# A change to a kernel

A Trainium2 kernel in Tile. Each change is traced through the code before it is run; then its result is given, and at the end why.

## The reference

~~~python
import jax, jax.numpy as jnp
from jax import lax
import numpy as np
D_MODEL = 1024
BATCH = 1
SEQ = 1024
DEPTH = 1
SB_HEADS = 8
SB_HEAD_DIM = 64
SB_WIDTH = SB_HEADS * SB_HEAD_DIM
Q_BLOCK = 128
CONV_GROUPS = 8
CONV_GROUP_DIM = 64
CONV_WIDTH = CONV_GROUPS * CONV_GROUP_DIM
CONV_KSIZE = 3
N_BRANCHES = 2
N_GROUPS = 4
EXPERTS_PER_GROUP = 8
N_EXPERTS = N_GROUPS * EXPERTS_PER_GROUP
TOP_K_IN_GROUP = 2
D_EXPERT = 256
NORM_EPS = 1e-6
IN_SIZES = (SB_WIDTH, SB_WIDTH, SB_WIDTH, CONV_WIDTH, CONV_WIDTH, CONV_WIDTH, D_MODEL, D_MODEL)
IN_PROJ_WIDTH = sum(IN_SIZES)
IN_SPLITS = tuple(int(s) for s in np.cumsum(IN_SIZES)[:-1])
kernel_name = "hybrid_stickbreak_shortconv_hmoe"
def rms_norm(x, g):
    xf = x.astype(jnp.float32)
    y = xf * lax.rsqrt(jnp.mean(xf * xf, axis=-1, keepdims=True) + NORM_EPS)
    return (y * g.astype(jnp.float32)).astype(x.dtype)
def stick_breaking_attention(q, k, v):
    B, H, S, dh = q.shape
    n_blocks = S // Q_BLOCK
    scale = SB_HEAD_DIM ** -0.5
    kf = k.astype(jnp.float32)
    vf = v.astype(jnp.float32)
    key_pos = jnp.arange(S)
    def one_block(i):
        start = i * Q_BLOCK
        qb = lax.dynamic_slice_in_dim(q, start, Q_BLOCK, axis=2).astype(jnp.float32)
        z = jnp.einsum('bhqd,bhkd->bhqk', qb, kf) * scale
        q_pos = start + jnp.arange(Q_BLOCK)
        mask = key_pos[None, :] < q_pos[:, None]
        neg_log_1m_beta = jnp.where(mask, jax.nn.softplus(z), 0.0)
        tail = lax.cumsum(neg_log_1m_beta, axis=3, reverse=True) - neg_log_1m_beta
        a = jnp.where(mask, jnp.exp(jax.nn.log_sigmoid(z) - tail), 0.0)
        return jnp.einsum('bhqk,bhkd->bhqd', a, vf)
    out = lax.map(one_block, jnp.arange(n_blocks))
    out = jnp.transpose(out, (1, 0, 3, 2, 4)).reshape(B, S, H * dh)
    return out.astype(q.dtype)
def short_conv_mixer(b_gate, c_gate, u, conv_w):
    S = u.shape[1]
    cu = c_gate * u
    cu_pad = jnp.pad(cu, ((0, 0), (CONV_KSIZE - 1, 0), (0, 0)))
    y = conv_w[0] * cu_pad[:, 0:S]
    for j in range(1, CONV_KSIZE):
        y = y + conv_w[j] * cu_pad[:, j:j + S]
    return b_gate * y
def hierarchical_moe(h, w_rg, b_rg, w_re, b_re, w_gate, w_up, w_down):
    N = h.shape[0]
    hf = h.astype(jnp.float32)
    g_logits = hf @ w_rg.astype(jnp.float32) + b_rg.astype(jnp.float32)
    g_prob = jax.nn.softmax(g_logits, axis=-1)
    _, g_idx = lax.top_k(g_logits, 1)
    g_w = jnp.take_along_axis(g_prob, g_idx, axis=-1)
    e_logits = (hf @ w_re.astype(jnp.float32) + b_re.astype(jnp.float32)).reshape(N, N_GROUPS, EXPERTS_PER_GROUP)
    e_in_group = jnp.take_along_axis(e_logits, g_idx[:, :, None], axis=1)[:, 0]
    top_v, top_i = lax.top_k(e_in_group, TOP_K_IN_GROUP)
    top_w = jax.nn.softmax(top_v, axis=-1)
    within = jnp.sum(jax.nn.one_hot(top_i, EXPERTS_PER_GROUP, dtype=jnp.float32) * top_w[..., None], axis=1)
    combine = (jax.nn.one_hot(g_idx[:, 0], N_GROUPS, dtype=jnp.float32)[:, :, None]
               * within[:, None, :] * g_w[:, :, None]).astype(h.dtype)
    y = jnp.zeros_like(h)
    for g in range(N_GROUPS):
        sl = slice(g * EXPERTS_PER_GROUP, (g + 1) * EXPERTS_PER_GROUP)
        act = jax.nn.silu(jnp.einsum('nd,edf->nef', h, w_gate[sl])) * jnp.einsum('nd,edf->nef', h, w_up[sl])
        act = act * combine[:, g, :, None]
        y = y + jnp.einsum('nef,efd->nd', act, w_down[sl])
    return y
def setup_inputs(seed: int = 0) -> dict:
    key = jax.random.key(seed)
    ks = jax.random.split(key, 20)
    f32 = jnp.float32
    nrm = lambda k, shape, fan_in: jax.random.normal(k, shape, f32) * (fan_in ** -0.5)
    gain = lambda k, shape: 1.0 + 0.05 * jax.random.normal(k, shape, f32)
    return {
        "x": jax.random.normal(ks[0], (BATCH, SEQ, D_MODEL), f32),
        "norm_mix_g": gain(ks[1], (DEPTH, D_MODEL)),
        "w_in": nrm(ks[2], (DEPTH, D_MODEL, IN_PROJ_WIDTH), D_MODEL),
        "q_norm_g": gain(ks[3], (DEPTH, SB_HEAD_DIM)),
        "k_norm_g": gain(ks[4], (DEPTH, SB_HEAD_DIM)),
        "conv_w": nrm(ks[5], (DEPTH, CONV_KSIZE, CONV_WIDTH), CONV_KSIZE),
        "w_sb_branch": nrm(ks[6], (DEPTH, SB_WIDTH, D_MODEL), SB_WIDTH),
        "w_conv_branch": nrm(ks[7], (DEPTH, CONV_WIDTH, D_MODEL), CONV_WIDTH),
        "w_out": nrm(ks[8], (DEPTH, D_MODEL, D_MODEL), D_MODEL),
        "norm_ffn_g": gain(ks[9], (DEPTH, D_MODEL)),
        "w_router_group": nrm(ks[10], (DEPTH, D_MODEL, N_GROUPS), D_MODEL),
        "b_router_group": 0.01 * jax.random.normal(ks[11], (DEPTH, N_GROUPS), f32),
        "w_router_expert": nrm(ks[12], (DEPTH, D_MODEL, N_EXPERTS), D_MODEL),
        "b_router_expert": 0.01 * jax.random.normal(ks[13], (DEPTH, N_EXPERTS), f32),
        "w_gate_e": nrm(ks[14], (DEPTH, N_EXPERTS, D_MODEL, D_EXPERT), D_MODEL),
        "w_up_e": nrm(ks[15], (DEPTH, N_EXPERTS, D_MODEL, D_EXPERT), D_MODEL),
        "w_down_e": nrm(ks[16], (DEPTH, N_EXPERTS, D_EXPERT, D_MODEL), D_EXPERT),
    }
def reference(x, norm_mix_g, w_in, q_norm_g, k_norm_g, conv_w, w_sb_branch, w_conv_branch,
              w_out, norm_ffn_g, w_router_group, b_router_group, w_router_expert,
              b_router_expert, w_gate_e, w_up_e, w_down_e):
    B, S, D = x.shape
    for l in range(DEPTH):
        h = rms_norm(x, norm_mix_g[l])
        proj = h @ w_in[l]
        q, k, v, c_b, c_c, c_u, g_a, g_b = jnp.split(proj, IN_SPLITS, axis=-1)
        q = rms_norm(q.reshape(B, S, SB_HEADS, SB_HEAD_DIM), q_norm_g[l]).transpose(0, 2, 1, 3)
        k = rms_norm(k.reshape(B, S, SB_HEADS, SB_HEAD_DIM), k_norm_g[l]).transpose(0, 2, 1, 3)
        v = v.reshape(B, S, SB_HEADS, SB_HEAD_DIM).transpose(0, 2, 1, 3)
        branch_a = stick_breaking_attention(q, k, v) @ w_sb_branch[l]
        branch_b = short_conv_mixer(c_b, c_c, c_u, conv_w[l]) @ w_conv_branch[l]
        merged = jax.nn.sigmoid(g_a) * branch_a + jax.nn.sigmoid(g_b) * branch_b
        x = x + merged @ w_out[l]
        h2 = rms_norm(x, norm_ffn_g[l]).reshape(B * S, D)
        y = hierarchical_moe(h2, w_router_group[l], b_router_group[l], w_router_expert[l],
                             b_router_expert[l], w_gate_e[l], w_up_e[l], w_down_e[l])
        x = x + y.reshape(B, S, D)
    return x
_drawn_inputs = setup_inputs
def setup_inputs(seed=0):
    import zlib
    import numpy as np
    out = dict(_drawn_inputs(seed))
    spreads = {}
    factors = {'q_norm_g': 2.741, 'k_norm_g': 3.267, 'b_router_group': 4.12, 'b_router_expert': 3.675}
    for name, (base, spread) in spreads.items():
        noise = np.random.default_rng([zlib.crc32(name.encode()), seed]).standard_normal(out[name].shape)
        drawn = base * np.exp(spread * noise) if base else spread * noise
        out[name] = __import__('jax').numpy.asarray(drawn.astype(out[name].dtype))
    for name, factor in factors.items():
        out[name] = (out[name] * factor).astype(out[name].dtype)
    return out
~~~

## The kernel

This version passes the check below. Parts that the changes do not touch are left out, as marked.

~~~python
from contextlib import ExitStack
import concourse.bass as bass
import concourse.tile as tile
from concourse import mybir
from concourse._compat import with_exitstack
import concourse._compat as _compat
def _warn_once_fixed(msg, *args, **kwargs):
    pass
_compat.warn_once_per_call_stack = _warn_once_fixed
_compat.log.warn_once_per_call_stack = _warn_once_fixed
try:
    bass.log.warn_once_per_call_stack = _warn_once_fixed
except Exception:
    pass
F32 = mybir.dt.float32
F32R = mybir.dt.float32r
BF16 = mybir.dt.bfloat16
I32 = mybir.dt.int32
AF = mybir.ActivationFunctionType
OP = mybir.AluOpType
AX = mybir.AxisListType
D = 1024
N = 1024
NH = 8
DH = 64
NE = 32
DE = 256
EPS = 1e-6
SLOTS = 96
NEG = -1.0e30
# ... lines 31 to 37 left out
):
    nc = tc.nc
    V, S, G, T, Y = nc.vector, nc.scalar, nc.gpsimd, nc.tensor, nc.sync
    ctx.enter_context(tc.manual_schedule())
    def pool(name, side="left", bufs=1, space=None):
        kw = dict(space=space) if space is not None else dict(reuse_waits="tile")
        return tc.alloc_tile_pool(name=name, bufs=bufs, side=side, **kw)
    consts = pool("consts")
    psum = pool("psum", space=bass.MemoryType.PSUM)
    dram = pool("dram", space=bass.MemoryType.DRAM)
    PS = psum.tile([128, 8, 512], F32, name="PS")
    h2d = dram.tile([N, D], F32, name="h2d")
    x2 = x.rearrange("b n d -> (b n) d")
    win = w_in[0]
    def mm(o, a, b, start, stop):
        T.matmul(o, a, b, start=start, stop=stop)
    def mm3(o, aH, aL, bH, bL, start, stop):
        mm(o, aH, bH, start, False)
        mm(o, aH, bL, False, False)
        mm(o, aL, bH, False, stop)
    def bcast_row(ap, n):
        return bass.AP(tensor=ap.tensor, offset=ap.offset, ap=[[0, 128], [1, n]])
    wp = pool("wp")
    WH = wp.tile([128, 3072], F32R, name="WH")
    WL = wp.tile([128, 3072], F32R, name="WL")
# ... lines 63 to 66 left out
    VT0 = vtp.tile([128, 8, 2, 128], F32R, name="vt0")
    hTp = pool("hT")
    hH = hTp.tile([128, 8, N], F32R, name="hH")
    hL = hTp.tile([128, 8, N], F32R, name="hL")
    xp = pool("xp", side="right")
    XT = [xp.tile([128, D], F32, name=f"x{t}") for t in range(8)]
    XN = [xp.tile([128, D], F32, name=f"xn{t}") for t in range(2)]
    xsq = xp.tile([128, D], F32, name="xsq")
    rows = consts.tile([28, 128], F32, name="rows")
    gq = consts.tile([128, 2, DH], F32, name="gq")
    Y.dma_start(XT[0], x2[0:128, :])
    Y.dma_start(rows[0:8], norm_mix_g[0].rearrange("(k p) -> k p", p=128))
    Y.dma_start(rows[8:20], conv_w[0].rearrange("j (b c) -> (j b) c", c=128))
    Y.dma_start(rows[20:28], norm_ffn_g[0].rearrange("(k p) -> k p", p=128))
    jp = xp.tile([128, 256], F32, name="jp")
    G.iota(jp, pattern=[[1, 256]], base=0, channel_multiplier=-1, allow_small_or_imprecise_dtypes=True)
    identF = consts.tile([128, 128], F32, name="identF")
    V.tensor_scalar(identF, jp[:, 0:128], 0.0, None, op0=OP.is_equal)
    cols = consts.tile([128, 28], F32, name="cols")
    T.transpose(PS[:, 7, 0:28], rows, identF[0:28, 0:28])
    V.tensor_copy(cols, PS[:, 7, 0:28])
    g1 = cols[:, 0:8]
    identR = consts.tile([128, 128], F32R, name="identR")
    identB = consts.tile([128, 128], BF16, name="identB")
    maskB = consts.tile([128, 256], BF16, name="maskB")
    beforeB = consts.tile([128, 128], BF16, name="beforeB")
    onesB = consts.tile([128, 128], BF16, name="onesB")
    gqk = consts.tile([128, DH], F32, name="gqk")
    def more_consts():
        V.tensor_copy(identR, identF)
        V.tensor_copy(identB, identF)
        V.tensor_scalar(maskB, jp, 0.0, NEG, op0=OP.is_ge, op1=OP.mult)
        V.tensor_scalar(beforeB, jp[:, 0:128], 0.0, None, op0=OP.is_gt)
        V.memset(onesB, 1.0)
        V.scalar_tensor_tensor(gqk, gq[:, 0], DH ** -0.5, gq[:, 1], op0=OP.mult, op1=OP.mult)
    def cw(j, b):
        return cols[:, 8 + 4 * j + b:9 + 4 * j + b]
    nrA = consts.tile([128, 16], F32, name="nrA")
    nrM = consts.tile([128, 16], F32, name="nrM")
    def rsqrt(y, ss, n, count, V=V):
        m, a = nrM[:, :n], nrA[:, :n]
        V.tensor_scalar(m, ss, 1.0 / count, EPS, op0=OP.mult, op1=OP.add)
        V.tensor_scalar(y.bitcast(I32), m.bitcast(I32), -0.5, float(0x5F3759DF), op0=OP.mult, op1=OP.add)
        for _ in range(3):
            V.tensor_mul(a, y, y)
            if V is G:
                V.tensor_mul(a, a, m)
                V.tensor_scalar(a, a, -0.5, 1.5, op0=OP.mult, op1=OP.add)
                V.tensor_mul(y, a, y)
            else:
                V.scalar_tensor_tensor(a, a, -0.5, m, op0=OP.mult, op1=OP.mult)
                V.scalar_tensor_tensor(y, a, 1.5, y, op0=OP.add, op1=OP.mult)
    WR = {}
    def w3_load(idx, kk, v=None):
        base, i = (0, idx) if idx < 4 else (1536, idx - 4)
        v = brp.tile([128, 1024], F32, name="br")[:, 0:768] if v is None else v
        v = v.rearrange("p (k j c) -> p k j c", k=2, j=3)
        for a in range(2):
            k = 2 * kk + a
            src = win[k * 128:(k + 1) * 128, base:base + 1536].rearrange("p (j c) -> p j c", j=3)
            Y.dma_start(v[:, a], src[:, :, i * 128:(i + 1) * 128])
        WR[idx, kk] = v
    def w3_split(idx, k):
        r = WR[idx, k // 2][:, k % 2]
        S.activation(WH3[:, k], r, AF.Copy, scale=g1[:, k:k + 1])
        V.scalar_tensor_tensor(WL3[:, k], r, g1[:, k:k + 1], WH3[:, k], op0=OP.mult, op1=OP.subtract)
        if idx and k in (1, 3):
            w3_load(idx, k // 2 + 2)
    xss = xp.tile([128, 8], F32, name="xss")
    xrs = xp.tile([128, 8], F32, name="xrs")
    def norm1s(t):
        S.activation(xsq, XT[t], AF.Square, accum_out=xss[:, t:t + 1])
        rsqrt(xrs[:, t:t + 1], xss[:, t:t + 1], 1, D, V if t == 0 else G)
    def norm1x(t):
        V.tensor_scalar(XN[t % 2], XT[t], xrs[:, t:t + 1], None, op0=OP.mult)
    def norm1b(t, n=1):
        xn = XN[t % 2]
        pb = PS[:, 2 * (t % 2):2 * (t % 2) + 2, :].rearrange("p b (k c) -> p (b k) c", c=128)
        tsl = slice(t * 128, (t + 1) * 128)
        for i in range(n):
            ks = slice(8 // n * i, 8 // n * (i + 1))
            for k in range(8 // n * i, 8 // n * (i + 1)):
                T.transpose(pb[:, k], xn[:, k * 128:(k + 1) * 128], identF)
            S.activation(hH[:, ks, tsl], pb[:, ks], AF.Copy)
            V.tensor_sub(hL[:, ks, tsl], pb[:, ks], hH[:, ks, tsl])
    FN1, FN2 = 4, 2
    LAG = 2
    PREP = [(0, 4, 6), (2, 8, 10), (8, 13, 16), (16, 20, 23), (24, 28, 31), (31, 36, 39), (41, 46, 49), (56, 61, 63)]
    ep = pool("ep")
    raw = ep.tile([128, 8, 256], F32, name="raw")
    qsq = ep.tile([128, 2, 256], F32, name="qsq")
    qss = ep.tile([128, 8, 4], F32, name="qss")
    qrs = ep.tile([128, 8, 4], F32, name="qrs")
    SETS = [ep.tile([128, 3, N], F32R, name=f"set{i}") for i in range(2)]
    VT = [VT0, ep.tile([128, 8, 2, 128], F32R, name="vt1")]
    ST = [ep.tile([128, 2, 384], F32R, name=f"st{i}") for i in range(2)]
    class Fill:
        def __init__(self):
            self.q, self.post, self.debt, self.slot = [], [], 0.0, 0
        def run(self, cost):
            self.debt += cost
            self.slot += 1
            while self.debt > 0:
                held = set()
                for i, (fn, c, blocked, kind) in enumerate(self.q):
                    if kind not in held:
                        if not blocked():
                            break
                        held.add(kind)
                    if len(held) == 2:
                        i = len(self.q)
                        break
                else:
                    i = len(self.q)
                if i == len(self.q):
                    self.debt = 0.0
                    return
                del self.q[i]
                fn()
                self.debt -= c
        def flush(self):
            todo, self.post = self.post, []
            for f in todo:
                f()
        def until(self, cond):
            while not cond():
                self.flush()
                if not cond():
                    self.run(max(0.01, 0.01 - self.debt))
    fill = Fill()
    busy = {}
    staged, wready = {}, {}
    prepped, scored, done = set(), set(), set()
    def early(since, lag):
        return since is None or fill.slot < since + lag
    def never():
        return False
    def w3_next(p, k):
        w3_split(p, k)
        wready[p, k] = fill.slot
    def qkv_mm(p, t, k, b):
        o = PS[:, b, 0:384]
        tsl = slice(t * 128, (t + 1) * 128)
        mm3(o, hH[:, k, tsl], hL[:, k, tsl], WH[:, k * 384:(k + 1) * 384],
            WL[:, k * 384:(k + 1) * 384], k == 0, k == 7)
        if t == 6 and k < 2:
            w3_load(p + 1, k)
        if t == 7:
            fill.post.append(lambda: w3_next(p + 1, k))
        if k == 7:
            busy[b] = None
            fill.post.append(lambda: qkv_out(p, t, b))
    def qkv_out(p, t, b):
        vt = VT[p % 2]
        done.add((p, t))
        o = PS[:, b, 0:384]
        busy[b] = fill.slot
        if p:
            assert (2 * p - 2, t // 2) in staged and (2 * p - 1, t // 2) in staged
        S.activation(raw[:, t], o[:, 0:256], AF.Copy)
        S.activation(qsq[:, t % 2], o[:, 0:256], AF.Square)
        pv = o[:, 256:384].rearrange("p (h d) -> p h d", h=2)
        vf = vt[:, t].rearrange("p h d -> p (h d)")
        vh = bass.AP(tensor=vf.tensor, offset=vf.offset, ap=[vf.ap[0], [192, 2], [1, 64]])
        vl = bass.AP(tensor=vf.tensor, offset=vf.offset + 64, ap=[vf.ap[0], [64, 2], [1, 64]])
        S.activation(vh, pv, AF.Copy)
        V.tensor_sub(vl, pv, vh)
        V.tensor_reduce(qss[:, t], qsq[:, t % 2].rearrange("p (g d) -> p g d", d=64), axis=AX.X, op=OP.add)
        if t % 2 == 1:
            h2_ = slice(t - 1, t + 1)
            rs = qrs[:, h2_].rearrange("p t g -> p (t g)")
            rsqrt(rs, qss[:, h2_].rearrange("p t g -> p (t g)"), 8, DH, G)
            rv = raw[:, h2_].rearrange("p t (g d) -> p (t g) d", d=64)
            G.tensor_mul(rv, rv, rs[:, :, None].to_broadcast([128, 8, 64]))
            for a in range(2):
                qv = raw[:, t - 1 + a, 0:128].rearrange("p (g d) -> p g d", d=64)
                G.tensor_mul(qv, qv, gqk[:, None, :].to_broadcast([128, 2, 64]))
    def prep_stage(h, bt):
        c = 64 * (h % 2)
        t0 = 2 * bt
        st = ST[bt % 2]
        staged[h, bt] = fill.slot
        qn = raw[:, t0:t0 + 2, c:c + 64]
        S.activation(st[:, :, 0:64], qn, AF.Copy)
        V.tensor_sub(st[:, :, 64:128], qn, st[:, :, 0:64])
        kn = raw[:, t0:t0 + 2, 128 + c:192 + c][:, :, None, :].to_broadcast([128, 2, 2, 64])
        kh = st[:, :, 128:256].rearrange("p t (u d) -> p t u d", u=2)
        kl = st[:, :, 256:384].rearrange("p t (u d) -> p t u d", u=2)
        S.activation(kh, kn, AF.Copy)
        V.tensor_sub(kl, kn, kh)
    def prep_tr(h, bt, a):
        st = ST[bt % 2]
        pb = PS[:, 7, 0:384].rearrange("p (j c) -> p j c", j=3)
        for j in range(3):
            T.transpose(pb[:, j].bitcast(F32R), st[:, a, j * 128:(j + 1) * 128], identR)
        busy[7] = None
        fill.post.append(lambda: prep_out(h, bt, a))
    def prep_out(h, bt, a):
        assert h < 2 or h - 2 in scored
        pb = PS[:, 7, 0:384].rearrange("p (j c) -> p j c", j=3)
        tsl = slice((2 * bt + a) * 128, (2 * bt + a + 1) * 128)
        S.activation(SETS[h % 2][:, :, tsl], pb, AF.Copy)
        busy[7] = fill.slot
        if a == 1:
            prepped.add((h, bt))
    def stream(p, main):
        ev = {}
        def prep_at(h, bt, i0, i1, i2):
            if 0 <= h < NH:
                ev.setdefault(i0, []).append((lambda: fill.post.append(lambda: prep_stage(h, bt)), 0.0, never, 1))
                for i, a in ((i1, 0), (i2, 1)):
                    ev.setdefault(i, []).append((lambda a=a: prep_tr(h, bt, a), 0.16,
                                                 lambda: early(busy.get(7, 0), LAG) or early(staged.get((h, bt)), LAG), 1))
        prep_at(2 * p, 3, *PREP[0])
        for bt in range(4):
            prep_at(2 * p + 1, bt, *PREP[1 + bt])
        for bt in range(3):
            prep_at(2 * p + 2, bt, *PREP[5 + bt])
        i = 0
        for it in main:
            yield from ev.pop(i, [])
            yield it
            i += 1
        for i in sorted(ev):
            yield from ev[i]
    def qkv_items(p, banks):
        for t in range(8):
            b = banks[t % len(banks)]
            for k in range(8):
                yield (lambda t=t, k=k, b=b: qkv_mm(p, t, k, b), 0.49,
                       lambda t=t, k=k, b=b: (k == 0 and early(busy.get(b, 0), 1) or t == 0 and p and early(wready.get((p, k)), 1)
                                              or p and k == 7 and not {(2 * p - 2, t // 2), (2 * p - 1, t // 2)} <= set(staged)), 0)
    def conv_items(banks):
        for n, (j, half) in enumerate((j, half) for j in (1, 2, 0) for half in range(2)):
            b = banks[n % len(banks)]
            for k in range(8):
                yield (lambda j=j, half=half, b=b, k=k: conv_mm(j, half, b, k), 0.65,
                       lambda n=n, b=b, k=k: (k == 0 and early(busy.get(b, 0), 1) or n == 0 and early(wready.get((4, k)), 1)
                                              or k == 7 and (NH - 1, min(n, 3)) not in staged), 0)
    def conv_mm(j, half, b, k):
        hs = slice(half * 512, (half + 1) * 512)
        mm3(PS[:, b, :], WH3[:, k, j, :], WL3[:, k, j, :], hH[:, k, hs], hL[:, k, hs], k == 0, k == 7)
        if k == 7:
            busy[b] = None
            fill.post.append(lambda: conv_out(j, half, b))
    def conv_out(j, half, b):
        hs = slice(half * 512, (half + 1) * 512)
        ps = PS[:, b, :]
        busy[b] = fill.slot
        rf = raw.rearrange("p t c -> p (t c)")
        cc, cu = rf[:, 0:N], rf[:, N:2 * N]
        vf = VT0.rearrange("p t h d -> p (t h d)")
        if j == 1:
            S.activation(cc[:, hs], ps, AF.Copy)
        elif j == 2:
            V.tensor_mul(cu[:, hs], cc[:, hs], ps)
            if half:
                conv_taps(V, cc, cu, 0)
        else:
            V.tensor_mul(cc[:, hs], cc[:, hs], ps)
            S.activation(vf[:, hs], cc[:, hs], AF.Copy)
            V.tensor_sub(vf[:, N + half * 512:N + (half + 1) * 512], cc[:, hs], vf[:, hs])
    def conv_taps(E, y, cu, b):
        E.tensor_scalar(y, cu, cw(2, b), None, op0=OP.mult)
        E.scalar_tensor_tensor(y[:, 1:N], cu[:, 0:N - 1], cw(1, b), y[:, 1:N], op0=OP.mult, op1=OP.add)
        E.scalar_tensor_tensor(y[:, 2:N], cu[:, 0:N - 2], cw(0, b), y[:, 2:N], op0=OP.mult, op1=OP.add)
    def att_units(h):
        us = []
        for i in range(4):
            w = [256, 512, 256, 512][i]
            cm = 1 if i >= 2 else 0
            for c in range(cm, -1, -1):
                us.append((h, i, c, w if c == cm else 512, c == cm))
        return us
    state = {"sp": 0, "n": 0}
    def s1(n, u):
        h, i, c, w, diag = u
        st = SETS[h % 2]
        z = PS[:, 0:2, 0:w]
        for j in range(2):
            t = 2 * i + j
            zj = z[:, j]
            qs = st[:, 0, t * 128:(t + 1) * 128]
            for v in range(2):
                mm(zj, qs, st[:, 1 + v, 512 * c:512 * c + w], v == 0, v == 1 and not diag)
            if diag:
                if j == 0:
                    mm(zj[:, w - 256:w], identB, maskB, False, True)
                else:
                    mm(zj[:, w - 128:w], identB, maskB[:, 0:128], False, True)
        if (i, c) == (3, 0):
            scored.add(h)
        P, B = PT[n % 2], BT[n % 3]
        S.activation(P[:, :, 0:w], z, AF.Sigmoid, scale=-1.0)
        S.activation(B[:, :, 0:w], z, AF.Sigmoid)
    def s2_scan(n, u):
        h, i, c, w, diag = u
        P = PT[n % 2]
        if diag:
            V.memset(P[:, :, w:w + 1], 1.0)
        for j in range(2):
            pr = P[:, j, 0:w][:, ::-1]
            V.tensor_tensor_scan(pr, pr, pr, 1.0 if diag else P[:, j, w:w + 1], op0=OP.mult, op1=OP.bypass)
        if c:
            V.tensor_copy(PT[(n + 1) % 2][:, :, 512:513], P[:, :, 0:1])
    def s2_mul(n, u):
        w = u[3]
        P, B = PT[n % 2], BT[n % 3]
        V.tensor_mul(B[:, :, 0:w], B[:, :, 0:w], P[:, :, 1:w + 1])
    def s3(n, u, nxt, nxt2, budget):
        h, i, c, w, diag = u
        B = BT[n % 3]
        vt = VT[(h // 2) % 2]
        av = PS[:, 6, 0:256]
        hl = []
        for sp in range(w // 256):
            tr = 4 + state["sp"] % 2
            ahl = AHL[state["sp"] % 3]
            state["sp"] += 1
            for sj in range(2):
                for j in range(2):
                    T.transpose(PS[:, tr, (sj * 2 + j) * 128:(sj * 2 + j + 1) * 128],
                                B[:, j, (sp * 2 + sj) * 128:(sp * 2 + sj + 1) * 128], identF)
            S.activation(ahl[:, 0], PS[:, tr], AF.Copy)
            hl.append((tr, ahl))
        tr, ahl = hl[0]
        V.tensor_sub(ahl[:, 1], PS[:, tr], ahl[:, 0])
        fill.run(budget / 3)
        if nxt2:
            s1(n + 2, nxt2)
        if nxt:
            s2_scan(n + 1, nxt)
        for tr, ahl in hl[1:]:
            V.tensor_sub(ahl[:, 1], PS[:, tr], ahl[:, 0])
        if nxt:
            s2_mul(n + 1, nxt)
        fill.flush()
        fill.run(budget / 3)
        for sp, (tr, ahl) in enumerate(hl):
            for sj in range(2):
                s = 4 * c + 2 * sp + sj
                for v in range(2):
                    mm(av, vt[:, s, h % 2, :], ahl[:, v, sj * 256:(sj + 1) * 256],
                       diag and sp == 0 and sj == 0 and v == 0,
                       c == 0 and sp == w // 256 - 1 and sj == 1 and v == 1)
        if c == 0:
            m = slice(64 * (h % 2), 64 * (h % 2) + 64)
            o = slice(64 - 64 * (h % 2), 128 - 64 * (h % 2))
            S.activation(AVT[m], av[o], AF.Copy)
            V.tensor_add(attF[m, h // 2, i * 256:(i + 1) * 256], av[m], AVT[m])
        fill.flush()
        fill.run(budget / 3)
    def load_x1(t):
        Y.dma_start(XT[t], x2[t * 128:(t + 1) * 128, :])
    rawf = raw.rearrange("p t c -> p (t c)")
    w3_load(0, 0)
    w3_load(0, 1)
    load_x1(1)
    w3_load(0, 2, rawf[:, 0:768])
    w3_load(0, 3, rawf[:, 768:1536])
    load_x1(2)
    for a, g in enumerate((q_norm_g, k_norm_g)):
        Y.dma_start(gq[:, a], bcast_row(g, DH))
    for t in range(3, 8):
        load_x1(t)
    norm1s(0)
    norm1x(0)
    for k in range(4):
        w3_split(0, k)
    norm1s(1)
    norm1b(0, 2)
    for k in range(4, 8):
        w3_split(0, k)
    norm1s(2)
    fill.q += stream(-1, qkv_items(0, [4, 5, 6]))
    def fill_n(n):
        n = len(fill.q) - n
        while len(fill.q) > n:
            fill.run(max(0.01, 0.01 - fill.debt))
    norm1x(1)
    for t in range(8):
        fill_n(4 if t == 0 else 2)
        if t + 1 < 8:
            norm1b(t + 1)
        if t + 3 < 8:
            norm1s(t + 3)
        if t == 0:
            more_consts()
        fill_n(4)
        if t + 2 < 8:
            norm1x(t + 2)
        if t < 7:
            fill.until(lambda: (0, t) in done)
    xp.release()
    attp = pool("attF", side="right")
    attF = attp.tile([128, 4, N], F32, name="attF")
    ap = pool("ap")
    PT = [ap.tile([128, 2, 516], F32, name=f"pt{i}") for i in range(2)]
    BT = [ap.tile([128, 2, 512], F32, name=f"bt{i}") for i in range(3)]
    AHL = [ap.tile([128, 2, 512], F32R, name=f"ahl{i}") for i in range(3)]
    AVT = ap.tile([128, 256], F32, name="avt")
    UN = []
    for h in range(NH):
        UN += att_units(h)
    cost = {256: 0.55, 512: 1.0}
    per_pair = 2 * sum(cost[u[3]] for u in att_units(0))
    FILL = 40.0
    def unit(n):
        return UN[n] if n < len(UN) else None
    fill.q += stream(0, qkv_items(1, [2, 3]))
    fill.until(lambda: {(0, 0), (0, 1)} <= prepped)
    s1(0, UN[0])
    s1(1, UN[1])
    fill.flush()
    fill_n(FN1)
    s2_scan(0, UN[0])
    s2_mul(0, UN[0])
    fill.flush()
    fill_n(FN2)
    for n, u in enumerate(UN):
        h = u[0]
        if n and h % 2 == 0 and UN[n - 1][0] != h:
            p = h // 2
            fill.q += stream(p, qkv_items(p + 1, [2, 3]) if p < 3 else conv_items([2, 3]))
        nx2 = unit(n + 2)
        if nx2:
            fill.until(lambda: all((nx2[0], bt) in prepped for bt in range(nx2[1] + 1)))
        s3(n, u, unit(n + 1), nx2, FILL * cost[u[3]] / per_pair)
    fill.until(lambda: not fill.q and not fill.post)
    ap.release()
    ep.release()
    hTq = hTp
    hlp = pool("hlp")
    aH = hlp.tile([128, 4, N], F32R, name="aH")
    aL = hlp.tile([128, 4, N], F32R, name="aL")
    c3 = hlp.tile([128, 2, 3, N], F32R, name="c3")
    v0 = VT0.rearrange("p t h d -> p (t h d)")
    cH = [v0[:, 0:N]] + [c3[:, 0, b] for b in range(3)]
    cL = [v0[:, N:2 * N]] + [c3[:, 1, b] for b in range(3)]
    class Job:
        pass
    jobs = []
    def job(src, nk, gain, mH, mL, post):
        j = Job()
        j.src, j.nk, j.gain, j.mH, j.mL, j.post = src, nk, gain, mH, mL, post
        j.slot = len(jobs) % 3
        jobs.append(j)
    def job_load(j):
        nk = j.nk
        rt = brp.tile([128, 1024], F32, name="br")
        r = rt.rearrange("p (k c) -> p k c", c=128)
        Y.dma_start(r[:, 0:nk], j.src.rearrange("(k p) c -> p k c", p=128))
        j.wH = WH[:, j.slot * 1024:(j.slot + 1) * 1024].rearrange("p (k c) -> p k c", c=128)
        j.wL = WL[:, j.slot * 1024:(j.slot + 1) * 1024].rearrange("p (k c) -> p k c", c=128)
        if j.gain:
            for k in range(nk):
                S.activation(j.wH[:, k], r[:, k], AF.Copy, scale=g1[:, k:k + 1])
                V.scalar_tensor_tensor(j.wL[:, k], r[:, k], g1[:, k:k + 1], j.wH[:, k],
                                       op0=OP.mult, op1=OP.subtract)
        else:
            S.activation(j.wH[:, 0:nk], r[:, 0:nk], AF.Copy)
            V.tensor_sub(j.wL[:, 0:nk], r[:, 0:nk], j.wH[:, 0:nk])
    def job_mm(j, pair):
        for k in range(j.nk):
            seq = ((j.wH, j.mH), (j.wH, j.mL), (j.wL, j.mH))
            for q, (w, m) in enumerate(seq):
                for half in range(2):
                    mm(PS[:, 2 * pair + half, :], w[:, k], m[k][:, half * 512:(half + 1) * 512],
                       k == 0 and q == 0, k == j.nk - 1 and q == 2)
        j.post(PS[:, 2 * pair:2 * pair + 2, :].rearrange("p b c -> p (b c)"))
    hHk = [hH[:, k] for k in range(8)]
    hLk = [hL[:, k] for k in range(8)]
    aHk = [aH[:, k] for k in range(4)]
    aLk = [aL[:, k] for k in range(4)]
    cp = pool("cp", bufs=2)
    cst = {}
    def conv_jobs(b):
        def post_c(ps):
            cst["cc"] = cp.tile([128, N], F32, name="cc")
            S.activation(cst["cc"], ps, AF.Copy)
        def post_u(ps):
            cu = cp.tile([128, N], F32, name="cu")
            V.tensor_mul(cu, cst["cc"], ps)
            conv_taps(V, cst["cc"], cu, b)
        def post_b(ps):
            y = cst["cc"]
            V.tensor_mul(y, y, ps)
            S.activation(cH[b], y, AF.Copy)
            V.tensor_sub(cL[b], y, cH[b])
        for base, post in ((2048, post_c), (2560, post_u), (1536, post_b)):
            c0 = base + b * 128
            job(win[:, c0:c0 + 128], 8, True, hHk, hLk, post)
    mst = {}
    mjobs = []
    def merge_jobs(b):
        blk = slice(b * 128, (b + 1) * 128)
        def post_gb(ps):
            S.activation(mst["mg"][:, :, b, :], ps.rearrange("p (t c) -> p t c", c=128), AF.Sigmoid)
        def post_bb(ps):
            mg = mst["mg"][:, :, b, :]
            V.tensor_mul(mg, mg, ps.rearrange("p (t c) -> p t c", c=128))
        def post_ga(ps):
            mst[b] = mst["mp"].tile([128, N], F32, name="sga")
            S.activation(mst[b], ps, AF.Sigmoid)
        def post_ba(ps):
            V.tensor_mul(mst[b], mst[b], ps)
            mg = mst["mg"][:, :, b, :]
            (G if b < 6 else V).tensor_add(mg, mg, mst[b].rearrange("p (t c) -> p t c", c=128))
# ... lines 575 to 595 left out
    OW = {}
    hHf = hH.rearrange("p k n -> p (k n)")
    hLf = hL.rearrange("p k n -> p (k n)")
    MHL = [hLf[:, i * 2048:(i + 1) * 2048].rearrange("p (v b c) -> p v b c", v=2, b=8) for i in (1, 2)]
    MHL.append(VT0.rearrange("p t h d -> p (t h d)").rearrange("p (v b c) -> p v b c", v=2, b=8))
    def out_w(k):
        r = brp.tile([128, 1024], F32, name="br")
        Y.dma_start(r, w_out[0][k * 128:(k + 1) * 128, :])
        if k < 3:
            sl = slice(1024 * ((len(jobs) + k) % 3), 1024 * ((len(jobs) + k) % 3) + 1024)
            OW[k] = (WH[:, sl], WL[:, sl])
        else:
            v = hHf[:, (k - 3) * 2048:(k - 2) * 2048] if k < 7 else hLf[:, 0:2048]
            OW[k] = (v[:, 0:1024], v[:, 1024:2048])
        S.activation(OW[k][0], r, AF.Copy)
        V.tensor_sub(OW[k][1], r, OW[k][0])
    def merged_hl(t, b0=0, b1=8):
        m = MHL[t % 3]
        S.activation(m[:, 0, b0:b1], MG[:, t, b0:b1], AF.Copy)
        V.tensor_sub(m[:, 1, b0:b1], MG[:, t, b0:b1], m[:, 0, b0:b1])
    NCJ = 9
    for n, j in enumerate(jobs):
        if n == NCJ:
            cp.release()
            mgp = pool("mgp", side="right")
            MG = mgp.tile([128, 8, 8, 128], F32, name="mg")
            mst["mg"] = MG
            mst["mp"] = pool("mp", side="right", bufs=2)
        left = len(jobs) - n
        if left > 2:
            job_load(jobs[n + 2])
# ... lines 627 to 637 left out
        elif left == 1:
            out_w(1)
            for t in range(2):
                merged_hl(t, 6, 7)
        job_mm(j, (n - len(jobs)) % 4)
    OUT_K = (3, 4, 5, 6, 0, 1, 2, 7)
    for t in range(2):
# ... lines 645 to 649 left out
    OHA = rc.tile([128, NE], F32, name="oha")
    OHB = rc.tile([128, NE], BF16, name="ohb")
    RK = rc.tile([128, 16], F32, name="rk")
    GE = rc.tile([128, 16], F32, name="ge")
    iot = rc.tile([128, 128], F32, name="iot")
    G.iota(iot, pattern=[[1, 128]], base=0, channel_multiplier=0, allow_small_or_imprecise_dtypes=True)
    iog = rc.tile([128, 4, 8], F32, name="iog")
    G.iota(iog, pattern=[[1, 4], [0, 8]], base=0, channel_multiplier=0, allow_small_or_imprecise_dtypes=True)
    tok = rc.tile([128, 8], F32, name="tok")
    G.iota(tok, pattern=[[128, 8]], base=1, channel_multiplier=1, allow_small_or_imprecise_dtypes=True)
    dumpc = rc.tile([128, 1], F32, name="dumpc")
    G.iota(dumpc, pattern=[[0, 1]], base=N + 1, channel_multiplier=1, allow_small_or_imprecise_dtypes=True)
    idx = rc.tile([128, NE], I32, name="idx")
    slw = rc.tile([128, 2, NE], F32, name="slw")
    wsl, rsl = slw[:, 0], slw[:, 1]
    TW = rc.tile([128, 16, 3], F32, name="TW")
    incl = rc.tile([128, NE], F32, name="incl")
    nxi = rc.tile([1, 1], I32, name="nxi")
# ... lines 668 to 674 left out
    CH = []
    lst = {"n": 0}
    def load_chunk(r, i, wg, wu, wd, Y=Y):
        if i < 4:
            v = r.rearrange("p (k j c) -> p k j c", k=2, j=2)
            for j, w in enumerate((wg, wu)):
                Y.dma_start(v[:, :, j], w[i * 256:(i + 1) * 256].rearrange("(k p) c -> p k c", p=128))
        else:
            Y.dma_start(r, wd[(i - 4) * 128:(i - 3) * 128])
    def load_upto(n, ring=0, Y=Y):
        while lst["n"] < min(n, len(chunks)):
            e, i = chunks[lst["n"]]
            load_chunk(CH[lst["n"] % (ring or len(chunks))], i, w_gate_e[0, e], w_up_e[0, e], w_down_e[0, e], Y)
            lst["n"] += 1
    NCA, NCB, NPRE = 6, 13, 4
    NC = NCA + 14 + NCB
    cha = pool("cha", side="right")
    CH += [cha.tile([128, 1024], F32, name=f"cha{i}") for i in range(NCA)]
    xop = pool("xop", side="right")
    XR = [xop.tile([128, D], F32, name=f"xr{i}") for i in range(4)]
    HX = [xop.tile([128, D], F32, name=f"hx{i}") for i in range(2)]
    X1T = xop.tile([128, 8, 128], F32, name="x1t")
    g2 = xop.tile([128, D], F32, name="g2")
    op = pool("op", side="right")
    sqj = op.tile([128, D], BF16, name="sqj")
    n2s = op.tile([128, 16], F32, name="n2s")
    n2r = op.tile([128, 8], F32, name="n2r")
    wr = op.tile([128, 8, 36], F32, name="wrt")
    rb = op.tile([128, 36], F32, name="rb")
    LG = [op.tile([128, 40], F32, name=f"lg{i}") for i in range(2)]
    def load_x(t):
        Y.dma_start(XR[t % 4], x2[t * 128:(t + 1) * 128, :])
# ... lines 707 to 721 left out
    def out_mm(t, k, halves=(0, 1)):
        m, (wh, wl) = MHL[t % 3], OW[k]
        for half in halves:
            hs = slice(half * 512, (half + 1) * 512)
            mm3(PS[:, 2 * (t % 2) + half, :], m[:, 0, k], m[:, 1, k], wh[:, hs], wl[:, hs],
                k == OUT_K[0], k == OUT_K[-1])
    sm = pool("sm", side="right", bufs=2)
    RNK = PS[:, 6, 64:96]
    TAB = PS[0:SLOTS, 7, 0:NE]
    TABW = PS[0:SLOTS, 5, 0:2 * NE]
    pb = PS[:, 4, :].rearrange("p (k c) -> p k c", c=128)
    st = {}
    def add_x(t, half):
        hs = slice(half * 512, (half + 1) * 512)
        xr = XR[t % 4][:, hs]
        V.tensor_add(xr, xr, PS[:, 2 * (t % 2) + half, :])
        S.activation(sqj[:, hs], xr, AF.Square, accum_out=n2s[:, 2 * t + half:2 * t + half + 1])
    def put_x(t, half):
        tsl, hs = slice(t * 128, (t + 1) * 128), slice(half * 512, (half + 1) * 512)
        G.tensor_mul(HX[t % 2][:, hs], XR[t % 4][:, hs], g2[:, hs])
        Y.dma_start(h2d[tsl, hs], HX[t % 2][:, hs])
        Y.dma_start(out[tsl, hs], XR[t % 4][:, hs])
    def norm2(t, E):
        ss = n2s[:, 2 * t:2 * t + 1]
        E.tensor_add(ss, ss, n2s[:, 2 * t + 1:2 * t + 2])
        rsqrt(n2r[:, t:t + 1], ss, 1, D, E)
    def tr_x(t, half):
        xr = XR[t % 4]
        for k in range(4):
            kk = 4 * half + k
            T.transpose(pb[:, k], xr[:, kk * 128:(kk + 1) * 128], identF)
        S.activation(X1T[:, 4 * half:4 * half + 4], pb, AF.Copy)
    def route(t):
# ... lines 755 to 760 left out
        m8 = sm.tile([128, 2, 8], F32, name="m8")
        i8 = sm.tile([128, 2, 8], mybir.dt.uint32, name="i8")
        s = sm.tile([128, 12], F32, name="s")
        pen = sm.tile([128, NE], F32, name="pen")
        OH = sm.tile([128, 2, NE], F32, name="OH")
        ohs = sm.tile([128, NE], BF16, name="ohs")
        tw = sm.tile([128, 2, 3, NE], F32, name="tw")
# ... lines 768 to 795 left out
    def rank(t):
# ... lines 797 to 802 left out
        R = sm.tile([128, 2, SLOTS], F32, name="R")
        pr = sm.tile([128, 2, NE], F32, name="pr")
# ... lines 805 to 812 left out
    def table(t):
        R, tw = st.pop(t)
        for c in range(2):
            i = 2 * t + c
            mm(TAB, R[:, c], tw[:, c, 0], i == 0, i == 15)
        for c in range(2):
            i = 2 * t + c
            mm(TABW, R[:, c], tw[:, c, 1:3].rearrange("p a e -> p (a e)"), i == 0, i == 15)
# ... lines 821 to 823 left out
    CH += [brp.tile([128, 1024], F32, name="br") for _ in range(2)]
# ... lines 825 to 827 left out
    def sched(t, n):
        for f, a in EV.get((t, n), ()):
            f(*a)
    EV = {}
    def at(t, n, f, *a):
        EV.setdefault((t, n), []).append((f, a))
    def stages(t, a, b, c, d, e):
        at(*a, tr_x, t, 0)
        at(*b, tr_x, t, 1)
        at(*c, route, t)
        at(*d, rank, t)
        at(*e, table, t)
# ... lines 840 to 844 left out
    def finish(t):
        for half in range(2):
            add_x(t, half)
        norm2(t, G)
        for half in range(2):
            put_x(t, half)
# ... lines 851 to 866 left out
    for half in range(2):
        for n, k in enumerate(OUT_K):
            out_mm(t, k, (half,))
            if n % 2:
                sched(t, 4 * half + n // 2)
            if half and n == 1:
                tr_x(7, 0)
        add_x(7, half)
# ... lines 875 to 881 left out
    t2 = sm.tile([128, NE], F32, name="t2")
# ... lines 883 to 885 left out
    ext = rc.tile([128, NE], F32, name="ext")
    cnt = rc.tile([128, NE], F32, name="cnt")
    def count_slots():
        mm(RNK, onesB, OHB, True, True)
        V.tensor_copy(cnt, RNK)
        V.memset(ext, 0.0)
        for r in range(1, (N - 1) // SLOTS + 1):
            V.scalar_tensor_tensor(ext, cnt, float(SLOTS * r), ext, op0=OP.is_gt, op1=OP.add)
        V.tensor_tensor_scan(incl, ext, ext, 0.0, op0=OP.add, op1=OP.bypass)
        V.tensor_copy(nxi, incl[0:1, NE - 1:NE])
# ... lines 896 to 899 left out
    XE = [XR[i][0:SLOTS] for i in range(3)]
    XET = [me.tile([128, 2, 8, SLOTS], F32R, name=f"xet{i}") for i in range(2)]
    YE = [XR[3][0:SLOTS], me.tile([SLOTS, D], F32, name="ye")]
    SG = [me.tile([SLOTS, DE], F32, name="sg")] * 2
    AC = [me.tile([SLOTS, DE], F32, name=f"ac{i}") for i in range(2)]
    ACT_ = [me.tile([128, 2, 2, SLOTS], F32R, name=f"act{i}") for i in range(2)]
    HW = [(WH[:, i * 1024:(i + 1) * 1024], WL[:, i * 1024:(i + 1) * 1024]) for i in range(3)]
# ... lines 907 to 909 left out
    CH += [chb.tile([128, 1024], F32, name=f"chb{i}") for i in range(NCB)]
    load_upto(NCA + 14 + NPRE, NC)
    gate = dram.tile([1, 16], F32, name="gate")
    def gather(e):
        G.indirect_dma_start(out=XE[e % 3][:, :], out_offset=None, in_=h2d[:, :],
                             in_offset=bass.IndirectOffsetOnAxis(ap=idx[0:SLOTS, e:e + 1], axis=0),
                             bounds_check=N - 1, oob_is_err=False)
    split = {}
    cst2 = {"n": 0, "h": 0}
    def split_chunk(r, key):
        wh, wl = HW[cst2["h"] % len(HW)]
        cst2["h"] += 1
        S.activation(wh, r, AF.Copy)
        V.tensor_sub(wl, r, wh)
        split[key] = (wh, wl)
    def split_upto(n):
        while cst2["n"] < min(n, len(chunks)):
            e, i = chunks[cst2["n"]]
            split_chunk(CH[cst2["n"] % NC], (e, i))
            cst2["n"] += 1
            load_upto(cst2["n"] + NC, NC)
    def expert_mm(e, i, xt, at, o):
        wh, wl = split.pop((e, i))
        if i < 4:
            for kk in range(2):
                k = 2 * i + kk
                cs = slice(kk * 512, (kk + 1) * 512)
                mm3(o, xt[:, 0, k], xt[:, 1, k], wh[:, cs], wl[:, cs], k == 0, k == 7)
        else:
            k = i - 4
            for half in range(2):
                hs = slice(half * 512, (half + 1) * 512)
                mm3(PS[0:SLOTS, 2 + half, :], at[:, 0, k], at[:, 1, k], wh[:, hs], wl[:, hs], k == 0, k == 1)
    def xT(e):
        xe = XE[e % 3]
        xt = XET[e % 2]
        for half in range(2):
            pb = PS[:, 4 + half, 0:4 * SLOTS].rearrange("p (k c) -> p k c", c=SLOTS)
            for k in range(4):
                kk = half * 4 + k
                T.transpose(pb[:, k], xe[:, kk * 128:(kk + 1) * 128], identF[0:SLOTS, 0:SLOTS])
            S.activation(xt[:, 0, half * 4:half * 4 + 4], pb, AF.Copy)
            V.tensor_sub(xt[:, 1, half * 4:half * 4 + 4], pb, xt[:, 0, half * 4:half * 4 + 4])
    pos = {"n": 0}
    def gateup(e):
        xt = XET[e % 2]
        o = PS[0:SLOTS, e % 2, :]
        for i in range(4):
            expert_mm(e, i, xt, None, o)
            pos["n"] += 1
            split_upto(pos["n"] + 3)
        sg, ac = SG[e % 2], AC[e % 2]
        S.activation(sg, o[:, 0:DE], AF.Silu, scale=rsl[0:SLOTS, e:e + 1])
        V.scalar_tensor_tensor(ac, o[:, DE:2 * DE], wsl[0:SLOTS, e:e + 1], sg, op0=OP.mult, op1=OP.mult)
    def aT(e):
        ac, at = AC[e % 2], ACT_[e % 2]
        pb = PS[:, 6, 0:2 * SLOTS].rearrange("p (k c) -> p k c", c=SLOTS)
        for k in range(2):
            T.transpose(pb[:, k], ac[:, k * 128:(k + 1) * 128], identF[0:SLOTS, 0:SLOTS])
        S.activation(at[:, 0], pb, AF.Copy)
        V.tensor_sub(at[:, 1], pb, at[:, 0])
    def down(e):
        at, ye = ACT_[e % 2], YE[e % 2]
        for k in range(2):
            expert_mm(e, 4 + k, None, at, None)
            pos["n"] += 1
            split_upto(pos["n"] + 3)
        S.activation(ye, PS[0:SLOTS, 2:4, :].rearrange("p b c -> p (b c)"), AF.Copy)
        G.indirect_dma_start(out=out[:, :], out_offset=bass.IndirectOffsetOnAxis(ap=idx[0:SLOTS, e:e + 1], axis=0),
                             in_=ye[:, :], in_offset=None, compute_op=OP.add)
# ... lines 980 to 998 left out
    ROT = [lp.tile([128, SLOTS], F32, name=f"ro{i}") for i in range(2)]
    cj = lp.tile([128, 1], F32, name="cj")
    le = lp.tile([128, 2, NE], F32, name="le")
    es = lp.tile([128, 4], F32, name="es")
    ei = lp.tile([1, 1], I32, name="ei")
    rr = lp.tile([128, 2, 16], F32, name="rr")
    ix = lp.tile([128, 1], I32, name="ix")
    wx = lp.tile([128, 5], F32, name="wx")
# ... lines 1007 to 1049 left out
_INS = ['x', 'norm_mix_g', 'w_in', 'q_norm_g', 'k_norm_g', 'conv_w', 'w_sb_branch', 'w_conv_branch',
        'w_out', 'norm_ffn_g', 'w_router_group', 'b_router_group', 'w_router_expert', 'b_router_expert',
        'w_gate_e', 'w_up_e', 'w_down_e']
def kernel(**inputs):
# ... lines 1054 to 1060 left out
    for name in _INS:
        a = _np.ascontiguousarray(inputs[name])
        arrays[f"in_{name}_dram"] = a
        args.append(nc.dram_tensor(f"in_{name}_dram", a.shape, _mybir.dt.from_np(a.dtype), kind="ExternalInput").ap())
    args.append(nc.dram_tensor("out_0_dram", (N + 128, D), _mybir.dt.float32, kind="ExternalOutput").ap())
    with _tile.TileContext(nc) as tc:
        tile_hybrid_block(tc, *args)
    r = _run(nc, [arrays], core_ids=[0])
    return r.results[0]["out_0_dram"][:N].reshape(1, N, D)
~~~

## The check

Each version is built for the chip and then run in the instruction-level simulator with its race detector on. The run must end, and the outputs must be finite and agree with the reference within bounds. A version can fail by a data race, a semaphore race, a deadlock, NaN or inf, wrong values, a read of memory that it has not written, or a refusal by the build. The simulator fills memory that was never written with NaN and refuses most reads of bytes that still belong to an earlier tile. Tile gives a tile its slot at its first write; tiles of one tag take their slots in the order in which the code first writes them, while other ready work may be reordered; a deadlock over slots is found when the kernel is built.

## Change 1, to the kernel above

~~~diff
--- before.py
+++ after.py
@@ -149,8 +149,9 @@
                 T.transpose(pb[:, k], xn[:, k * 128:(k + 1) * 128], identF)
             S.activation(hH[:, ks, tsl], pb[:, ks], AF.Copy)
             V.tensor_sub(hL[:, ks, tsl], pb[:, ks], hH[:, ks, tsl])
+        fill.clk += 0.86
     FN1, FN2 = 4, 2
-    LAG = 2
+    LAG = (1.5,2,1,1)
     PREP = [(0, 4, 6), (2, 8, 10), (8, 13, 16), (16, 20, 23), (24, 28, 31), (31, 36, 39), (41, 46, 49), (56, 61, 63)]
     ep = pool("ep")
     raw = ep.tile([128, 8, 256], F32, name="raw")
@@ -162,10 +163,9 @@
     ST = [ep.tile([128, 2, 384], F32R, name=f"st{i}") for i in range(2)]
     class Fill:
         def __init__(self):
-            self.q, self.post, self.debt, self.slot = [], [], 0.0, 0
+            self.q, self.post, self.debt, self.clk = [], [], 0.0, 0.0
         def run(self, cost):
             self.debt += cost
-            self.slot += 1
             while self.debt > 0:
                 held = set()
                 for i, (fn, c, blocked, kind) in enumerate(self.q):
@@ -184,6 +184,7 @@
                 del self.q[i]
                 fn()
                 self.debt -= c
+                self.clk += c
         def flush(self):
             todo, self.post = self.post, []
             for f in todo:
@@ -192,18 +193,21 @@
             while not cond():
                 self.flush()
                 if not cond():
+                    n = len(self.q)
                     self.run(max(0.01, 0.01 - self.debt))
+                    if len(self.q) == n:
+                        self.clk += 0.2
     fill = Fill()
     busy = {}
     staged, wready = {}, {}
     prepped, scored, done = set(), set(), set()
     def early(since, lag):
-        return since is None or fill.slot < since + lag
+        return since is None or fill.clk < since + lag
     def never():
         return False
     def w3_next(p, k):
         w3_split(p, k)
-        wready[p, k] = fill.slot
+        wready[p, k] = fill.clk
     def qkv_mm(p, t, k, b):
         o = PS[:, b, 0:384]
         tsl = slice(t * 128, (t + 1) * 128)
@@ -220,7 +224,7 @@
         vt = VT[p % 2]
         done.add((p, t))
         o = PS[:, b, 0:384]
-        busy[b] = fill.slot
+        busy[b] = fill.clk
         if p:
             assert (2 * p - 2, t // 2) in staged and (2 * p - 1, t // 2) in staged
         S.activation(raw[:, t], o[:, 0:256], AF.Copy)
@@ -245,7 +249,7 @@
         c = 64 * (h % 2)
         t0 = 2 * bt
         st = ST[bt % 2]
-        staged[h, bt] = fill.slot
+        staged[h, bt] = fill.clk
         qn = raw[:, t0:t0 + 2, c:c + 64]
         S.activation(st[:, :, 0:64], qn, AF.Copy)
         V.tensor_sub(st[:, :, 64:128], qn, st[:, :, 0:64])
@@ -266,7 +270,7 @@
         pb = PS[:, 7, 0:384].rearrange("p (j c) -> p j c", j=3)
         tsl = slice((2 * bt + a) * 128, (2 * bt + a + 1) * 128)
         S.activation(SETS[h % 2][:, :, tsl], pb, AF.Copy)
-        busy[7] = fill.slot
+        busy[7] = fill.clk
         if a == 1:
             prepped.add((h, bt))
     def stream(p, main):
@@ -276,7 +280,7 @@
                 ev.setdefault(i0, []).append((lambda: fill.post.append(lambda: prep_stage(h, bt)), 0.0, never, 1))
                 for i, a in ((i1, 0), (i2, 1)):
                     ev.setdefault(i, []).append((lambda a=a: prep_tr(h, bt, a), 0.16,
-                                                 lambda: early(busy.get(7, 0), LAG) or early(staged.get((h, bt)), LAG), 1))
+                                                 lambda: early(busy.get(7, 0), LAG[0]) or early(staged.get((h, bt)), LAG[1]), 1))
         prep_at(2 * p, 3, *PREP[0])
         for bt in range(4):
             prep_at(2 * p + 1, bt, *PREP[1 + bt])
@@ -294,14 +298,14 @@
             b = banks[t % len(banks)]
             for k in range(8):
                 yield (lambda t=t, k=k, b=b: qkv_mm(p, t, k, b), 0.49,
-                       lambda t=t, k=k, b=b: (k == 0 and early(busy.get(b, 0), 1) or t == 0 and p and early(wready.get((p, k)), 1)
+                       lambda t=t, k=k, b=b: (k == 0 and early(busy.get(b, 0), LAG[2]) or t == 0 and p and early(wready.get((p, k)), LAG[3])
                                               or p and k == 7 and not {(2 * p - 2, t // 2), (2 * p - 1, t // 2)} <= set(staged)), 0)
     def conv_items(banks):
         for n, (j, half) in enumerate((j, half) for j in (1, 2, 0) for half in range(2)):
             b = banks[n % len(banks)]
             for k in range(8):
                 yield (lambda j=j, half=half, b=b, k=k: conv_mm(j, half, b, k), 0.65,
-                       lambda n=n, b=b, k=k: (k == 0 and early(busy.get(b, 0), 1) or n == 0 and early(wready.get((4, k)), 1)
+                       lambda n=n, b=b, k=k: (k == 0 and early(busy.get(b, 0), LAG[2]) or n == 0 and early(wready.get((4, k)), LAG[3])
                                               or k == 7 and (NH - 1, min(n, 3)) not in staged), 0)
     def conv_mm(j, half, b, k):
         hs = slice(half * 512, (half + 1) * 512)
@@ -312,7 +316,7 @@
     def conv_out(j, half, b):
         hs = slice(half * 512, (half + 1) * 512)
         ps = PS[:, b, :]
-        busy[b] = fill.slot
+        busy[b] = fill.clk
         rf = raw.rearrange("p t c -> p (t c)")
         cc, cu = rf[:, 0:N], rf[:, N:2 * N]
         vf = VT0.rearrange("p t h d -> p (t h d)")
@@ -356,6 +360,7 @@
                     mm(zj[:, w - 128:w], identB, maskB[:, 0:128], False, True)
         if (i, c) == (3, 0):
             scored.add(h)
+        fill.clk += 0.85 * w / 512
         P, B = PT[n % 2], BT[n % 3]
         S.activation(P[:, :, 0:w], z, AF.Sigmoid, scale=-1.0)
         S.activation(B[:, :, 0:w], z, AF.Sigmoid)
@@ -389,6 +394,7 @@
                                 B[:, j, (sp * 2 + sj) * 128:(sp * 2 + sj + 1) * 128], identF)
             S.activation(ahl[:, 0], PS[:, tr], AF.Copy)
             hl.append((tr, ahl))
+            fill.clk += 0.43
         tr, ahl = hl[0]
         V.tensor_sub(ahl[:, 1], PS[:, tr], ahl[:, 0])
         fill.run(budget / 3)
@@ -409,6 +415,7 @@
                     mm(av, vt[:, s, h % 2, :], ahl[:, v, sj * 256:(sj + 1) * 256],
                        diag and sp == 0 and sj == 0 and v == 0,
                        c == 0 and sp == w // 256 - 1 and sj == 1 and v == 1)
+        fill.clk += 0.85 * w / 512
         if c == 0:
             m = slice(64 * (h % 2), 64 * (h % 2) + 64)
             o = slice(64 - 64 * (h % 2), 128 - 64 * (h % 2))
@@ -442,7 +449,11 @@
     def fill_n(n):
         n = len(fill.q) - n
         while len(fill.q) > n:
+            m = len(fill.q)
             fill.run(max(0.01, 0.01 - fill.debt))
+            if len(fill.q) == m:
+                fill.flush()
+                fill.clk += 0.2
     norm1x(1)
     for t in range(8):
         fill_n(4 if t == 0 else 2)
@@ -470,7 +481,7 @@
         UN += att_units(h)
     cost = {256: 0.55, 512: 1.0}
     per_pair = 2 * sum(cost[u[3]] for u in att_units(0))
-    FILL = 40.0
+    FILL = 44.0
     def unit(n):
         return UN[n] if n < len(UN) else None
     fill.q += stream(0, qkv_items(1, [2, 3]))
~~~

### Trace

1. The diff, hunk by hunk.
   - `norm1b` adds `fill.clk += 0.86`, once per call, after its `for i` loop.
   - `LAG` becomes the tuple `(1.5,2,1,1)`.
   - `Fill` drops `slot` and gains `clk = 0.0`. `run` no longer advances a counter at entry; it adds the cost of each item after running it.
   - `until` adds 0.2 when a `run` pops nothing.
   - `early` compares `fill.clk`. `wready`, `staged` and `busy` are stamped with `fill.clk` (PS banks 2 to 7).
   - The `prep_tr` guards use `LAG[0]` and `LAG[1]`; `qkv_items` and `conv_items` use `LAG[2]` and `LAG[3]`.
   - `s1` and `s3` add to the clock.
   - `fill_n` flushes and adds 0.2 when nothing was popped.
   - `FILL` becomes 44.0.
   No tile, shape, tag or engine instruction is added. Only the order in which existing instructions are written can change.

2. Names. `fill` is bound at `fill = Fill()`; the first call of `norm1b` is `norm1b(0, 2)`, far below it, so the closure resolves. No remaining printed use of `slot` belongs to `Fill`: `j.slot` is on `Job`. Every printed use of `LAG` is indexed. This part holds.

3. Can the build loop for ever? `until` flushes and then adds 0.2 on an empty pass. `fill_n` also flushes and adds 0.2. Stamps of `None` are replaced by flushed posts, and finite lags are passed by the clock. The order within each kind is first in, first out, so the staged condition at `k == 7` is met once the kind 1 items advance. No endless loop appears in the printed lines.

4. What does the written order decide? Under Tile, the tracked dependencies follow the order of the accesses as written, so a reader written before its producer gets the older bytes with full synchronisation. Among the guards that keep order are the `None` stamps, the `staged` test at `k == 7` and the assert in `qkv_out`. The `prep_stage` item is queued with `0.0, never, 1`: it has no guard on `done`. It relies only on its place in the queue behind the main items. Question: can kind 1 overtake kind 0?

5. The selection loop answers it:
   `if kind not in held:` / `if not blocked():` / `break` / `held.add(kind)`.
   When the front item of kind 0 is blocked, kind 0 enters `held`, all later kind 0 items are skipped, and the first kind 1 item is examined. If that is a `prep_stage` item, `never()` returns False and it is taken, however far back it stands. So the kernel depends on kind 0 not being blocked at a moment when the next kind 1 item is a `prep_stage` whose `raw` is not ready.

6. First trip before the change. `fill.q += stream(-1, qkv_items(0, [4, 5, 6]))`. With p = -1, `prep_at(-2, ...)` and `prep_at(-1, ...)` are skipped by `0 <= h`. The events are `prep_at(0, bt, *PREP[5 + bt])`: (31,36,39), (41,46,49), (56,61,63). The first `run` set `slot` to 1, and `early(busy.get(4, 0), 1)` tested 1 < 0 + 1, False. The first qkv item ran at once.

7. First trip after the change. Before the t loop, only `norm1b(0, 2)` touches the clock: `norm1s`, `norm1x` and `w3_split` do not, and nothing has been popped. So `clk` = 0.86. `fill_n(4)` is called at t = 0. `run(0.01)`: the item (t=0, k=0, b=4) tests `early(busy.get(4, 0), LAG[2])`, which is 0.86 < 0 + 1, True. It is blocked and kind 0 is held. Items k = 1 to 7 of t = 0 and all later qkv items are skipped because their kind is held. At index 31 stands the stage item for (h=0, bt=0), kind 1, `never`. It is taken; `fn()` appends `prep_stage(0, 0)` to `fill.post`. Its cost is 0.0, so the debt stays 0.01 and the loop repeats: kind 0 is still blocked, and the next kind 1 item is `prep_tr(0, 0, 0)`, with `early(busy.get(7, 0), 1.5)`: 0.86 < 1.5, blocked. Both kinds are held, so `run` returns.

8. Is that post flushed before `raw` is written? In `fill_n`, one item was popped, so `len(fill.q) == m` is False and there is no flush on this pass. On the second pass both kinds are still blocked at 0.86, nothing is popped, and the new lines run `fill.flush()` and then `fill.clk += 0.2`. The flush writes out `prep_stage(0, 0)` now. No `qkv_mm` has been issued, hence no `qkv_out(0, 0)` or `qkv_out(0, 1)`. The clock then reads 1.06 and the qkv items start.

9. What does `prep_stage(0, 0)` read? It takes `raw[:, 0:2, 0:64]` and `raw[:, 0:2, 128:192]`, flat elements below 512. Those bytes were filled by `w3_load(0, 2, rawf[:, 0:768])`, the first projection's weight chunk, already split by `w3_split(0, 4)` and `w3_split(0, 5)`. So the read is of written, finite bytes in the same tile, and the dependency on the DMA is tracked. No unwritten read and no race arises here; the data are `w_in` rows instead of normalised q and k.

10. Is the wrong staging repaired later? `staged[0, 0]` is 0.86 and the stage item is gone from the queue. `ST[0]` is next written by `prep_stage(0, 2)`, which stands behind `prep_tr(0, 0, 0)` and `prep_tr(0, 0, 1)` in kind 1. These two transpose the weight rows, and `prep_out` copies them into `SETS[0][:, :, 0:256]`. `prepped` gains (0, 0), and `s1` for head 0 uses it as queries and keys 0 to 255. Nothing rewrites these columns for head 0; head 2 is the next user of `SETS[0]`.

11. Does something fail louder before this? `prep_out` asserts `h < 2 or h - 2 in scored`, which passes for h = 0. `identR` is written by `more_consts()` at t = 0: in the first `fill_n(4)`, after the stage item, three qkv items are popped (clock 1.06 to 2.53), and `prep_tr` is not reached because kind 0 is unblocked. `hH` order: `until(lambda: (0, t) in done)` stops right after tile t's eighth item and its flush, so tile t + 1 is read only after its `norm1b`. The `qkv_out` assert for p = 1 sees (0, 0) staged and passes.

12. Size of the error. The staged rows are weights of standard deviation near 1/32, so z is near zero for head 0 wherever queries or keys lie in 0 to 255, and the sigmoids are near 0.5: finite. The reference scales normalised q and k by gains near 2.7 and 3.3, so its logits are far from zero. Head 0's attention is wrong for all tokens that weigh these keys, and this feeds `w_sb_branch`, the residual and the router, where choices may flip.

13. Weighing. The early `prep_stage(0, 0)` follows from fixed Python arithmetic (0.86 < 1), so it occurs in every build. Banks and slots keep tracked dependencies, so no race or hang is indicated. The forecast is finite, wrong output.

Verdict before the run: it gives wrong values (chance of passing: 4 in 100).

### Result

The version gave wrong values.

~~~text
output 0 (1, 1024, 1024): relative error 6.461e-02 (under 2e-2 is asked for); farthest at (0, 173, 656): -0.3463181257247925 for 1.2685378789901733
~~~

## Trying a fix

Steps 7 to 10 found this fault: at `clk` 0.86 bank 4 reads as busy, and `prep_stage(0, 0)` stages weight rows. Head 0 then attends wrongly over tokens 0 to 255, which fits farthest point (0, 173, 656) and error 6.461e-02. The repair must hold each stage item until `qkv_out` has written its second tile, wherever kind 0 stalls.

~~~diff
--- before.py
+++ after.py
@@ -278,5 +278,6 @@
         def prep_at(h, bt, i0, i1, i2):
             if 0 <= h < NH:
-                ev.setdefault(i0, []).append((lambda: fill.post.append(lambda: prep_stage(h, bt)), 0.0, never, 1))
+                ev.setdefault(i0, []).append((lambda: fill.post.append(lambda: prep_stage(h, bt)), 0.0,
+                                              lambda: (h // 2, 2 * bt + 1) not in done, 1))
                 for i, a in ((i1, 0), (i2, 1)):
                     ev.setdefault(i, []).append((lambda a=a: prep_tr(h, bt, a), 0.16,
~~~

`done` gains (h // 2, 2 * bt + 1) only in `qkv_out`, tiles go in order, so both halves of `raw` are written before staging. On the first stall nothing is popped, the clock reaches 1.06 and the projection starts. No circular wait appears: each `k == 7` item needs only stages of the previous pair. The remaining risk is `prep_out` running before `h - 2 in scored` under the clock and `FILL` of 44; the rough count leaves about nine items of margin. Chance of passing: 86 in 100.

The patched version passed the check.

The pass confirms the staging fault: the guard on `done` cures it by tying each stage item to the projection that fills `raw`, though the patched version was not run on a chip. It leaves the clock, the lags and `FILL` as changed. `busy.get(b, 0)` still makes an unused bank look busy at 0.86, so the first pass still stalls; `never` is now unused.

## Why change 1 failed

The queue rule decides the case. A `prep_stage` item carried `0.0, never, 1`, so only its place behind the projection items protected `raw`, and that place counts for nothing while the front kind 0 item is blocked. Before the change, `self.slot += 1` at entry made the first test 1 < 1, so that item ran. For the failing version, a chip would run the same written order and compute the same wrong attention (not run).

The trace in hindsight. Steps 5 to 8 decided it, and they hold: the unguarded kind 1 item, the blocked first test, then the flush on the empty pass. The result settles what step 12 left unstated, whether the error exceeds the bound. It also agrees with step 11 that nothing louder comes first. The pass of the patched version supports step 4, which had named the missing guard on `done`. The router flips in step 12 stay a guess; no run shows them.

To carry over. When the clock behind a software queue's lag tests is replaced, recompute the first test from its starting values, and check which unguarded item may overtake if that test now blocks. Guard such an item by the data it reads, not by its place in the queue.
